# A change to a kernel

A Trainium2 kernel in raw Bass. Each change is traced through the code before it is run; then its result is given, and at the end why.

## The inputs

From the reference program:

~~~python
D_MODEL = 1024
BATCH = 1
SEQ = 256
DEPTH = 2
CHUNK = 64
EPS = 1e-6
NEG_INF = -1e30
MIX_W = D_MODEL
N_HEADS_A = 16
N_KV_A = 2
GROUP_A = N_HEADS_A // N_KV_A
HEAD_DIM_A = MIX_W // N_HEADS_A
WINDOW = 128
WINDOW_CHUNKS = -(-WINDOW // CHUNK)
WIN_KEYS = WINDOW_CHUNKS * CHUNK
N_BUCKETS = 32
MAX_DISTANCE = 128
D_RNN = MIX_W
N_BLOCKS_RG = 8
BLOCK_RG = D_RNN // N_BLOCKS_RG
CONV_W = 4
RG_C = 8.0
N_HEADS_C = 4
DK_C = MIX_W // 2
DV_C = MIX_W
DK_HEAD_C = DK_C // N_HEADS_C
DV_HEAD_C = DV_C // N_HEADS_C
GATE_RANK = 16
GATE_TAU = 16.0
N_BRANCH = 3
D_FF = 2816
N_MOD = 9
IN_SPLITS = (N_HEADS_A * HEAD_DIM_A, N_KV_A * HEAD_DIM_A, N_KV_A * HEAD_DIM_A,
             D_RNN, D_RNN,
             DK_C, DK_C, DV_C, DV_C, GATE_RANK)
IN_WIDTH = sum(IN_SPLITS)
IN_OFFSETS = tuple(int(o) for o in np.cumsum(IN_SPLITS)[:-1])
kernel_name = 'chunk_causal_hybrid_swa_rglru_gla'
~~~

The reference program's inputs, by name, type and shape:

~~~text
x: float32 [1, 256, 1024]
c: float32 [1, 1024]
w_ada: float32 [2, 1024, 9216]
b_ada: float32 [2, 9216]
norm_g: float32 [2, 3, 1024]
w_ff_in: float32 [2, 2, 1024, 5632]
w_ff_out: float32 [2, 2, 2816, 1024]
w_in: float32 [2, 1024, 6416]
qk_norm_g: float32 [2, 2, 64]
attn_sinks: float32 [2, 16]
rel_bias: float32 [32, 16]
conv_w: float32 [2, 4, 1024]
conv_b: float32 [2, 1024]
rg_w: float32 [2, 2, 8, 128, 128]
rg_b: float32 [2, 2, 1024]
rg_lambda: float32 [2, 1024]
gla_wg: float32 [2, 16, 512]
gla_bg: float32 [2, 512]
gla_norm_g: float32 [2, 256]
w_branch: float32 [2, 3, 1024, 1024]
w_gate: float32 [2, 1024, 3072]
b_gate: float32 [2, 3072]
w_out: float32 [2, 1024, 1024]
~~~

## The kernel

This version passes the check below. Parts that the changes do not touch are left out, as marked.

~~~python
from contextlib import ExitStack
import numpy as np
import concourse.bass as bass
from concourse import mybir
F32 = mybir.dt.float32
F32R = mybir.dt.float32r
BF16 = mybir.dt.bfloat16
ACT = mybir.ActivationFunctionType
ALU = mybir.AluOpType
AX = mybir.AxisListType
P = 128
DEPTH = 2
D = 1024
T = 256
C = D // P
FF = 2816
NF = FF // 256
CH = 64
HEADS, HD = 16, 64
# ... lines 20 to 25 left out
NREL = 320
# ... lines 27 to 32 left out
K_L1, K_L2, K_L3, K_OUT = 35, 51, 67, 83
PAIRS = [(kind, b, j) for b, kind, js in ((1, "gate", (0, 1)), (1, "branch", (0, 1)), (1, "gate", (2, 3)), (1, "branch", (2, 3)),
                                          (2, "gate", (0, 1, 2, 3)), (2, "branch", (0, 1, 2, 3))) for j in js]
# ... lines 36 to 42 stand in the diff
PAIR_HALVES = [0, 1, 1, 1, 0, 1, 1, 1, 0, 1, 1, 1, 0, 1, 1, 1]
B_ADA, B_NORM, B_CONVW, B_CONVB, B_RGB, B_LAM, B_GBG, B_GNG, B_GATE, B_QG, B_KG = (
    0, 72, 96, 128, 136, 152, 160, 164, 166, 190, 191)
NPAR = 192
PARAM_LOADS = 12
class Steps:
    def __init__(self, eng, sem):
        self.eng, self.sem, self.n = eng, sem, 0
    def did(self, ins):
        ins.then_inc(self.sem, 1)
        self.n += 1
    def wait(self, back=0):
        self.eng.wait_ge(self.sem, self.n - back)
def ada_slot(a):
    in_mix = 20 <= a % (2 * ADA_BLOCKS) < 32
# ... lines 58 to 63 stand in the diff
    return max((b for b in range(a) if ada_slot(b) == ada_slot(a)), default=None)
def halves_before(table, j):
    return sum(table[:j])
def blocks_closed(table, j):
    return list(range(halves_before(table, j) // 2, halves_before(table, j + 1) // 2))
def build(nc, x, c, w_ada, b_ada, norm_g, w_ff_in, w_ff_out, w_in, qk_norm_g, attn_sinks, rel_bias,
          conv_w, conv_b, rg_w, rg_b, rg_lambda, gla_wg, gla_bg, gla_norm_g, w_branch, w_gate,
          b_gate, w_out, buckets, out):
    ctx = ExitStack()
    with ctx:
        def sb(name, shape, dt=F32):
            return ctx.enter_context(nc.sbuf_tensor(name, [P] + shape, dt))
        def sem(name):
            return ctx.enter_context(nc.semaphore(name))
# ... lines 78 to 83 left out
        hf = sb("hf", [C, T])
        sb("place_h", [32])
        h_hi, h_lo = sb("h_hi", [C, T], F32R), sb("h_lo", [C, T], F32R)
# ... lines 87 to 99 left out
        kk = sb("kk", [2, T])
        vtok = sb("vtok", [2, P])
# ... lines 102 to 104 left out
        qn = t512b[:, :].rearrange("p (a t) -> p a t", a=2)
        sc = scratch[:, 0:1280].rearrange("p (h k) -> p h k", h=4)
        pr = sb("pr", [4, 384])
        prT = scratch[:, 1280:2816].rearrange("p (h k) -> p h k", h=4)
# ... lines 109 to 117 left out
        g_qi, g_qe, g_ki, g_ks = (scratch[:, 256 * n:256 * n + 256] for n in range(4))
        g_v = scratch[:, 1024:1536].rearrange("p (m v) -> p m v", m=2)
        g_ksT = scratch[:, 1536:1792].rearrange("p (m d) -> p m d", m=2)
        g_S = scratch[:, 1792:2560].rearrange("p (n v) -> p n v", n=3)
        g_att = scratch[:, 2560:2688].rearrange("p (m q) -> p m q", m=2)
        g_attm = scratch[:, 2816:3072].rearrange("p (m q) -> p m q", m=2)
# ... lines 124 to 134 left out
        bias = sb("bias", [HEADS, 192])
        ident, ones, halves = sb("ident", [P]), sb("ones", [P]), sb("halves", [P])
        dup = sb("dup", [2, 2, CH])
        eps, tiny = sb("eps", [1]), sb("tiny", [1])
        par, ph = sb("par", [DEPTH, NPAR]), sb("ph", [DEPTH, NPAR])
        sinks = sb("sinks", [DEPTH, HEADS])
        cond = sb("cond", [C])
        mod = sb("mod", [DEPTH, 72])
        ma, ms = sb("ma", [C]), sb("ms", [C])
# ... lines 144 to 147 left out
        xrow = hf[:, :, :].rearrange("p (m a) t -> p m (a t)", m=2)
        crow = scratch[0:C, 512:640]
        tabl = scratch[0:32, 640:656]
        bkt = scratch[0:32, 704:704 + NREL]
        brel = scratch[0:HEADS, 1024:1024 + NREL]
        lu = scratch[:, 1408:1408 + 6 * DEPTH * C].rearrange("p (n k) -> p n k", n=6)
        rel_scratch = nc.dram_tensor("rel_scratch", (HEADS, 16, NREL), F32, kind="Internal").ap()
        ps = ctx.enter_context(nc.psum_tensor("ps", [P, 8, 512], F32))
        y_psum = ps[:, 4:8, 384:512].rearrange("p (t m) q -> p t m q", t=2)
        loaded = [sem(f"slab_loaded{i}") for i in range(RAW)]
        eps_ready, sc_saved, sqa_ready = sem("eps_ready"), sem("scores_saved"), sem("square_ready")
# ... lines 159 to 165 stand in the diff
         max_ready, exp_ready, p_ready, pT_done, pT_act, pT_dve, pv_done, gel_ready, th_ready,
         gx_ready, ta_ready, a_ready, w_ready, root_ready, thrc_ready, rcs_ready, yhi_ready, y_ready,
         yb_ready, qi_ready, att_done, att_saved, att_masked, ksT_done, ksT_saved, gv_saved, kv_done,
         S_ready, o_done, oscaled, oT_done, masks_clear, yc_ready, gth_ready, br_used, ysp_hi,
# ... lines 170 to 176 stand in the diff
             "max_ready exp_ready p_ready pT_done pT_act pT_dve pv_done gelu_ready tanh_ready "
             "gx_ready ta_ready a_ready w_ready root_ready thrc_ready rcs_ready yhi_ready y_ready "
# ... lines 179 to 181 left out
        ada_v = w_ada.rearrange("l (c p) n -> p l c n", p=P)
# ... lines 183 to 193 left out
        def ada_raw(a):
            s = ada_slot(a)
            return eyr[:, 2048 * s:2048 * s + 2048].rearrange("p (c n) -> p c n", c=4)
# ... lines 197 to 204 left out
        def ff_ada(l, f):
            first = ADA_BLOCKS * l + (4 if f == 0 else 16)
            return first, (6 if f == 0 or l + 1 < DEPTH else 2)
        def ff_halves(l, f, j):
            first, blocks = ff_ada(l, f)
            return [2 * first + h for h in range(halves_before(FF_HALVES, j), halves_before(FF_HALVES, j + 1))
                    if h < 2 * blocks]
        def ff_closed(l, f, j):
            first, blocks = ff_ada(l, f)
            return [first + m for m in blocks_closed(FF_HALVES, j) if m < blocks]
        def ff_groups(l, f):
            first, blocks = ff_ada(l, f)
# ... lines 217 to 223 left out
        def pair_halves(l, n):
            first = 2 * (ADA_BLOCKS * l + 10)
# ... lines 226 to 245 left out
        def _(sp):
            def load(p, src, to=None, pair=False):
# ... lines 248 to 250 left out
                to = slab_kn(raw, slot) if to is None else to
# ... lines 252 to 258 left out
                for a in ada_after(p):
                    ada(a)
            def load_rows(p, src):
                load(p, src, slab_rows(raw, p % RAW))
            def ada(a):
                before = ada_previous(a)
                if before is not None:
                    if before in ADA_DIRECT:
                        sp.wait_ge(ada_done, before // 2 + 1)
                    else:
                        sp.wait_ge(ada_weighed, ada_before(before) + 1)
                l, b, q = a // (2 * ADA_BLOCKS), (a // 2) % ADA_BLOCKS, a % 2
# ... lines 271 to 278 stand in the diff
                    sp.dma_start(ada_raw(a)[:, 2 * h:2 * h + 2, :], src[:, 2 * h:2 * h + 2, :]).then_inc(ada_loaded[ada_slot(a)], 16)
            sp.dma_start(crow, c[0, :].rearrange("(r f) -> r f", f=P)).then_inc(c_loaded, 16)
            for m in range(2):
                sp.dma_start(xrow[:, m, :], x[0, m * P:(m + 1) * P, :]).then_inc(x_loaded, 16)
            for a in range(4):
                ada(a)
            load(0, ffi_v[:, 0, 0, :, FF:FF + 256])
            load(1, ffi_v[:, 0, 0, :, 0:256])
            for a in range(4, ADA_START):
                ada(a)
            for l in range(DEPTH):
# ... lines 290 to 295 left out
                def gate(p, b, j):
# ... lines 297 to 348 left out
        def _(pool):
# ... lines 350 to 357 left out
            for n in range(4 * DEPTH):
# ... lines 359 to 365 left out
                for half in range(2):
                    rows = slice(64 * half, 64 * half + 64)
# ... lines 368 to 371 left out
        def _(pe):
            mm = nc.tensor.matmul
# ... lines 374 to 390 left out
            def rows_halves(p, bank, norm):
# ... lines 392 to 394 left out
                for step in range(C + LAG):
                    if step < C:
                        cc = step
                        pe.wait_ge(hhi_ready, C * norm + cc + 1)
# ... lines 399 to 402 left out
                    if step >= LAG:
                        cc = step - LAG
                        pe.wait_ge(h_ready, C * norm + cc + 1)
# ... lines 406 to 409 left out
            def stage_high(slabs, first, end):
                for cc in range(first, end):
                    pe.wait_ge(hhi_ready, cc + 1)
                    for p, bank in slabs:
                        pe.wait_ge(lo_ready, p + 1)
                        for t in range(2):
                            for b in (w_hi, w_lo):
                                mm(ps[:, bank, t * T:(t + 1) * T], slab_kn(b, p % SPLIT)[:, cc, t * P:(t + 1) * P], h_hi[:, cc, :],
                                   start=cc == 0 and b is w_hi and t == 0, stop=False, skip_group_check=True)
            def stage_low(slabs, first, end):
                for cc in range(first, end):
                    pe.wait_ge(h_ready, cc + 1)
                    for p, bank in slabs:
                        for t in range(2):
                            last = mm(ps[:, bank, t * T:(t + 1) * T], slab_kn(w_hi, p % SPLIT)[:, cc, t * P:(t + 1) * P],
                                      h_lo[:, cc, :], start=False, stop=cc == C - 1, skip_group_check=True)
                        if cc == C - 1:
                            last.then_inc(slab_done, 1)
            def by_chunks(p, bank, moving, pieces_ready, before, per):
                pe.wait_ge(lo_ready, p + 1)
                for cc in range(C):
                    if cc % per == 0:
                        pe.wait_ge(pieces_ready, before + cc // per + 1)
                    for t in range(2):
                        w = [slab_kn(b, p % SPLIT)[:, cc, t * P:(t + 1) * P] for b in (w_hi, w_lo)]
                        for q, (a, b) in enumerate(((w[0], moving[0]), (w[0], moving[1]), (w[1], moving[0]))):
# ... lines 436 to 458 stand in the diff
                    mm(ps[:, bank, :], zw[:, 0:P], zw.unsqueeze(1).broadcast_to((P, 2, T)), start=True, stop=True)
            def ada_group(first, blocks, s=0):
                pe.wait_ge(fold_ready, 4)
                pe.wait_ge(ada_folded, folded_before(first + blocks))
                pe.wait_ge(ada_saved, first)
                mm(ps[:, 7, 0:16 * blocks], fold[:, :], ada_part[:, s:s + blocks, :].rearrange("p b n -> p (b n)"),
                   start=True, stop=True).then_inc(ada_done, blocks)
            pe.wait_ge(consts_ready, 3)
            pe.wait_ge(c_loaded, 16)
            nc.tensor.transpose(ps[:, 5, 0:C], crow, ident[0:C, 0:C]).then_inc(c_turned, 1)
            pe.wait_ge(cond_ready, 1)
            pe.wait_ge(x_loaded, 32)
            for b in range(4):
# ... lines 472 to 475 left out
                last.then_inc(x_turned, 1)
            pe.wait_ge(rows_scaled, 2)
            for b in range(4):
# ... lines 479 to 483 left out
                last.then_inc(xr_turned, 1)
            def parameters(l):
                for a in range(2):
                    last = nc.tensor.transpose(ps[:, 3 - l, a * 96:a * 96 + 96], prow[:, l, a, :], ident[0:96, 0:96])
                last.then_inc(turned, 1)
            ada(0)
# ... lines 490 to 500 stand in the diff
                    for cc in range(2):
                        last = nc.tensor.transpose(ps[:, 4 + b, m * T + cc * P:m * T + (cc + 1) * P],
                                                   xT[:, 2 * b + cc, m * P:(m + 1) * P], ident[:, :])
                last.then_inc(turned_out, 1)
            for l in range(DEPTH):
                k0 = SLABS * l
                def sums(norm, *banks):
                    for b in banks:
                        pe.wait_ge(sq_ready, 4 * (norm - 1) + b + 1)
                        for cc in (2 * b, 2 * b + 1):
                            last = mm(ps[:, 0, 0:T], ones[:, :], hf[:, cc, :], start=cc == 0, stop=cc == C - 1)
                    if banks[-1] == 3:
                        last.then_inc(ss_done, 1)
                def lead(p, first_bank, norm, *banks):
                    pe.wait_ge(lo_ready, p + 1)
                    pe.wait_ge(mlo_ready, norm)
                    for cc in range(C):
                        pe.wait_ge(xlo_ready, C * (norm - 1) + cc + 1)
# ... lines 519 to 526 left out
                def ff(f, q):
# ... lines 528 to 547 left out
                            last.then_inc(slab_done, 1)
                    if norm == 0:
# ... lines 550 to 569 stand in the diff
                    for j in range(NF):
                        n = NF * (2 * l + f) + j
                        if j == 0 and norm:
                            pe.wait_ge(lead_scaled, norm)
                            rows_halves(gate_in[1], 4, norm)
                        elif j + 1 < NF:
                            pe.wait_ge(silu_ready, n + 1)
                            product(gate_in[j + 1], 4, (h_hi, h_lo))
                        if j == 8:
                            ada_group(*ff_groups(l, f)[0])
                        if j + 2 == NF:
                            if len(ff_groups(l, f)) > 1:
# ... lines 582 to 587 stand in the diff
                            product(up_in[j + 1], 5, (h_hi, h_lo))
                ff(0, 0)
# ... lines 590 to 592 left out
                for cc in range(C):
                    for q, (a, b) in enumerate(((0, 0), (0, 1), (1, 0))):
                        last = mm(ps[0:16, 6, 0:T + 2], slab_kn((w_hi, w_lo)[a], glr % SPLIT)[:, cc, 0:16],
                                  (xm_hi, xm_lo)[b][:, cc, :], start=cc == 0 and q == 0,
                                  stop=cc == C - 1 and q == 2, skip_group_check=True)
# ... lines 598 to 604 left out
                def turn_p(n):
# ... lines 606 to 608 left out
                    for hh in range(4):
                        for b in range(3):
                            last = nc.tensor.transpose(ps[:, 4 + hh, b * P:(b + 1) * P], pr[:, hh, b * P:(b + 1) * P],
                                                       ident[:, :])
                        last.then_inc(pT_done, 1)
# ... lines 614 to 626 stand in the diff
                    p = k0 + K_L1 + 4 * i
                    if i:
                        pe.wait_ge(gel_ready, n)
                        product(p, q_bank(i), (h_hi, h_lo))
                    if i == 0:
                        pe.wait_ge(kraw_ready, l + 1)
                        for g in range(2):
                            last = mm(ps[:, 7, g * T:(g + 1) * T], dup[:, g, :, :].rearrange("p r d -> p (r d)"), kraw[:, :],
# ... lines 635 to 639 left out
                    if i == 0:
# ... lines 641 to 648 left out
                        mm(ps[:, 6, :], halves[:, :], t512b[:, :], start=True, stop=True).then_inc(kss_done, 1)
                    pe.wait_ge(qsq_ready, n + 1)
                    mm(ps[:, 2, :], halves[:, :], t512a[:, :], start=True, stop=True).then_inc(qss_done, 1)
# ... lines 652 to 659 left out
                    for g in range(2):
                        for t in range(2):
                            last = mm(ps[:, 2 - g, t * T:(t + 1) * T], rgw[:, g, t, :], xc[:, t, :], start=True, stop=True)
# ... lines 663 to 665 left out
                        pe.wait_ge(kk_ready, l + 1)
                    else:
# ... lines 668 to 677 stand in the diff
                        pe.wait_ge(sc_saved, n + 1)
                        values(n - 1)
                def gate(p, b, j):
# ... lines 681 to 684 left out
                    product(p, 2 if b == 0 else j % 2, (h_hi, h_lo))
# ... lines 686 to 692 left out
                def outputs(n):
                    pe.wait_ge(masks_clear, 2 * l + 2)
# ... lines 695 to 707 stand in the diff
                    for vt in range(2):
                        for m in range(2):
# ... lines 710 to 712 left out
                for i in range(4):
# ... lines 714 to 730 left out
                    for m in range(2):
                        if i == 0 and m == 1:
                            turn_p(n + 3)
                        for cc in range(C):
                            w = [slab_kn(b, vc % SPLIT)[:, cc, :] for b in (w_hi, w_lo)]
                            hh = [b[:, cc, m * P:(m + 1) * P] for b in (h_hi, h_lo)]
# ... lines 737 to 752 left out
                    for ch in range(4):
                        rows, m = slice(64 * (ch % 2), 64 * (ch % 2) + 64), ch // 2
# ... lines 755 to 763 left out
                    for ch in range(3):
                        rows, m = slice(64 * (ch % 2), 64 * (ch % 2) + 64), ch // 2
# ... lines 766 to 795 left out
        def _(act):
            steps = Steps(act, act_steps)
            f = nc.scalar.activation
            act.wait_ge(c_turned, 1)
            f(cond[:, :], ps[:, 5, 0:C], ACT.Silu).then_inc(cond_ready, 1)
            act.preload_act_table_set("natural_log_exp_and_others")
            def rows(l, a, r0, src, n, signal):
                act.dma_start(prow[r0:r0 + n, l, a, :], src.rearrange("(r f) -> r f", f=P)).then_inc(signal, 16)
            def parameters(l, signal):
                rows(l, 0, B_ADA, b_ada[l], 72, signal)
                rows(l, 0, B_NORM, norm_g[l].rearrange("a d -> (a d)"), 24, signal)
                rows(l, 1, B_CONVW - 96, conv_w[l].rearrange("a d -> (a d)"), 32, signal)
                rows(l, 1, B_CONVB - 96, conv_b[l], 8, signal)
                rows(l, 1, B_RGB - 96, rg_b[l].rearrange("a d -> (a d)"), 16, signal)
                rows(l, 1, B_LAM - 96, rg_lambda[l], 8, signal)
                rows(l, 1, B_GBG - 96, gla_bg[l], 4, signal)
                rows(l, 1, B_GNG - 96, gla_norm_g[l], 2, signal)
                rows(l, 1, B_GATE - 96, b_gate[l], 24, signal)
                for half in range(2):
                    act.dma_start(prow[94:96, l, 1, half * HD:(half + 1) * HD], qk_norm_g[l, :, :]).then_inc(signal, 16)
                act.dma_start(sinks[:, l, :], attn_sinks[l:l + 1, :].broadcast_to((P, HEADS))).then_inc(signal, 16)
            parameters(0, first_loaded)
            act.wait_ge(x_loaded, 32)
# ... lines 819 to 823 left out
            steps.did(f(ors[:, :], oss[:, :], ACT.Ln, scale=1.0 / D, bias=eps[:, :]))
            steps.wait()
            f(ors[:, :], ors[:, :], ACT.Exp, scale=-0.5).then_inc(rstd_ready, 1)
            act.wait_ge(rstd_ready, 1)
            act.wait_ge(x_turned, 4)
            for m in range(2):
                f(xrow[:, m, :], xrow[:, m, :], ACT.Copy, scale=ors[:, m:m + 1]).then_inc(rows_scaled, 1)
            for b in range(4):
                f(xT[:, 2 * b:2 * b + 2, :].rearrange("p a t -> p (a t)"), ps[:, b, :], ACT.Copy).then_inc(x_ready, 1)
# ... lines 833 to 841 stand in the diff
            for l in range(DEPTH):
                k0 = SLABS * l
                def hi(p, cols=None):
# ... lines 845 to 847 left out
                    if cols is None:
                        f(w_hi[:, p % SPLIT, :], raw[:, p % RAW, :], ACT.Copy).then_inc(hi_ready, 1)
                    else:
                        f(slab_kn(w_hi, p % SPLIT)[:, :, 0:cols], slab_kn(raw, p % RAW)[:, :, 0:cols],
                          ACT.Copy).then_inc(hi_ready, 1)
                def rsqrt(to, sums, n, signal):
                    steps.did(f(to, sums, ACT.Ln, scale=1.0 / n, bias=eps[:, :]))
                    steps.wait()
                    f(to, to, ACT.Exp, scale=-0.5).then_inc(signal, 1)
                def ln_exp():
                    act.preload_act_table_set("natural_log_exp_and_others")
                def shift_column(norm):
                    act.wait_ge(ma_ready, norm)
                    f(xm_hi[:, :, T:T + 2], ms[:, :].unsqueeze(2).broadcast_to((P, C, 2)), ACT.Copy).then_inc(mhi_ready, 1)
                def expand(q, *banks):
                    for b in banks:
                        act.wait_ge(x_ready, 12 * l + 4 * q + b + 1)
                        f(hf[:, 2 * b:2 * b + 2, :], xT[:, 2 * b:2 * b + 2, :], ACT.Square).then_inc(sq_ready, 1)
                        for cc in (2 * b, 2 * b + 1):
                            f(xm_hi[:, cc, 0:T], xT[:, cc, :], ACT.Copy, scale=ma[:, cc:cc + 1]).then_inc(xhi_ready, 1)
# ... lines 868 to 872 left out
                def opening_pieces(s):
                    act.wait_ge(ma_opened, s + 1)
                    act.wait_ge(hf_ready, C)
# ... lines 876 to 883 stand in the diff
                    for cc in range(C):
                        if lead_silu and cc == 5:
                            act.wait_ge(lead_scaled, 3 * l + q)
                            for t in range(2):
                                last = f(t512a[:, t * T:(t + 1) * T], t512a[:, t * T:(t + 1) * T], ACT.Silu, bias=lead_bias[:, t:t + 1])
                            last.then_inc(silu_ready, 1)
                        act.wait_ge(hf_ready, C * (3 * l + q) + cc + 1)
                        f(h_hi[:, cc, :], hf[:, cc, :], ACT.Identity, bias=ms[:, cc:cc + 1]).then_inc(hhi_ready, 1)
                def ff(e, q):
                    gate_in, up_in, down = ff_slabs(l, e)
                    if l == 0 and e == 0:
# ... lines 895 to 910 stand in the diff
                            hi(up_in[0])
                            expand(q, 0, 1, 2, 3)
# ... lines 913 to 920 left out
                    def silu(p):
                        act.wait_ge(slab_done, p + 1)
# ... lines 923 to 928 stand in the diff
                            act.wait_ge(lam_ready, 1)
                            f(lu[:, 1, :], lu[:, 0, :], ACT.Exp, scale=-1.0).then_inc(lam_exp, 1)
                        if l == 0 and e == 0 and 3 <= j < 7:
                            act.wait_ge(rel_stored, 16)
                            for g in (2 * j - 6, 2 * j - 5):
                                spread = bass.AP(tensor=rel_scratch.tensor, offset=127 - 16 * g,
                                                 ap=[[NREL - 1, 16], [16 * NREL, HEADS], [1, 192]])
                                act.dma_start(bias[16 * g:16 * g + 16, :, :], spread).then_inc(bias_loaded, 16)
# ... lines 937 to 944 left out
                        f(hid_h[j % 2], t512b[:, :].rearrange("p (a t) -> p a t", a=2), ACT.Copy).then_inc(hid_hi_ready, 1)
# ... lines 946 to 951 left out
                def ex(to, signal):
                    steps.wait()
                    f(to, to, ACT.Exp, scale=-0.5).then_inc(signal, 1)
# ... lines 955 to 960 left out
                act.wait_ge(lead_scaled, 3 * l + 1)
                f(kraw[:, :], kraw[:, :], ACT.Identity, bias=lead_bias[:, 0:1]).then_inc(kraw_ready, 1)
                f(glrT, glrT, ACT.Identity, bias=lead_bias[0:16, 2:3]).then_inc(glr_saved, 1)
# ... lines 964 to 999 left out
                for i in range(4):
# ... lines 1001 to 1060 left out
                    for t in range(2):
                        for g, to in ((0, thr), (1, thi)):
                            last = f(to[:, t, :], ps[:, 2 - g, t * T:(t + 1) * T], ACT.Tanh, scale=0.5,
                                     bias=ph[:, l, B_RGB + 8 * g + t + i * 2:B_RGB + 8 * g + t + i * 2 + 1])
# ... lines 1065 to 1074 left out
                def gate(p, b, j):
# ... lines 1076 to 1082 left out
                    to = gth if b == 0 else gths[:, j, :]
                    for t in range(2):
                        col = B_GATE + 8 * b + t + j * 2
                        last = f(to[:, t * T:(t + 1) * T], ps[:, 2 if b == 0 else j % 2, t * T:(t + 1) * T], ACT.Tanh,
                                 scale=0.5, bias=ph[:, l, col:col + 1])
# ... lines 1088 to 1132 left out
                for s, (kind, b, j) in enumerate(PAIRS):
# ... lines 1134 to 1141 left out
                    if (kind, b, j) == ("gate", 2, 0):
                        act.wait_ge(yc_ready, 4 * l + 4)
                        act.wait_ge(slab_done, k0 + K_YC)
                        f(y_hi[:, :, :], rcs, ACT.Copy).then_inc(ysp_hi, 1)
                    if kind == "branch" and b == 2 and j > 0:
                        act.wait_ge(br_used, 12 * l + 8 + j)
                        f(h_hi[:, 2 * j - 2:2 * j, :], merged[:, 2 * j - 2:2 * j, :], ACT.Copy).then_inc(merged_hi, 1)
                act.wait_ge(br_used, 12 * l + 12)
                f(h_hi[:, 6:8, :], merged[:, 6:8, :], ACT.Copy).then_inc(merged_hi, 1)
# ... lines 1151 to 1153 left out
            for b in (1, 3):
                act.wait_ge(turned_out, b + 1)
                f(xrow[:, :, b * T:(b + 1) * T], ps[:, 4 + b, :].rearrange("p (m n) -> p m n", m=2), ACT.Copy).then_inc(out_copied, 1)
        @block.vector
        def _(dve):
            steps = Steps(dve, dve_steps)
            tt, ts, stt, cp = (nc.vector.tensor_tensor, nc.vector.tensor_scalar,
# ... lines 1161 to 1170 left out
            dve.wait_ge(consts_ready, 3)
            for g in range(2):
                for r in range(2):
# ... lines 1174 to 1180 stand in the diff
                for cc in range(4):
                    by = cond[:, 4 * q + cc:4 * q + cc + 1]
                    if q == 0 and cc == 0:
                        ins = ts(acc, w[:, cc, :], by, None, ALU.mult)
                    else:
                        if cc == 0:
                            dve.wait_ge(ada_weighed, ada_before(a))
                        else:
                            steps.wait()
                        ins = stt(acc, w[:, cc, :], by, acc, ALU.mult, ALU.add)
                    if cc < 3:
                        steps.did(ins)
                ins.then_inc(ada_weighed, 1)
            def fold_block(a, first):
                b = a // 2
                dve.wait_ge(ada_weighed, ada_before(a + 1))
                if b != first:
                    dve.wait_ge(ada_folded, folded_before(b))
                steps.did(nc.vector.transpose(ada_turned, ada_acc[:, b % 2, :]))
                if b == first:
                    dve.wait_ge(ada_done, first)
                steps.wait()
                nc.vector.tensor_reduce(ada_part[:, b - first, :], ada_turned.rearrange("p (n k) -> p n k", k=32), AX.X,
                                        ALU.add).then_inc(ada_folded, 1)
            def ada_columns(first, blocks):
                dve.wait_ge(ada_done, first + blocks)
                columns = mod[:, :, :].rearrange("p l n -> p (l n)")
                for q in range(4):
                    rows = slice(32 * q, 32 * q + 32)
                    last = cp(columns[rows, 4 * first:4 * first + 4 * blocks],
                              ps[rows, 7, 0:16 * blocks].rearrange("p (n q) -> p n q", q=4)[:, :, q])
                last.then_inc(ada_saved, blocks)
            def ada(b):
                dve.wait_ge(ada_done, b + 1)
                if 0 < b < ADA_START // 2:
                    pairs = mod[:, 0, 0:2 * C].rearrange("p (v k) -> p v k", v=2)
                    if b == 1:
                        cp(pairs[:, 1, 0:4], ps[:, 7, 0:4]).then_inc(ada_saved, 1)
                    else:
                        cp(pairs[:, :, 2 * b:2 * b + 2],
                           ps[:, 6 + b % 2, 0:4].rearrange("p (v k) -> p v k", v=2)).then_inc(ada_saved, 1)
                    return
                at = 4 * (b % ADA_BLOCKS)
                cp(mod[:, b // ADA_BLOCKS, at:at + 4], ps[:, 6 + b % 2, 0:4]).then_inc(ada_saved, 1)
# ... lines 1225 to 1266 left out
            for l in range(DEPTH):
                k0 = SLABS * l
                def lo(p, cols=None):
                    dve.wait_ge(hi_ready, p + 1)
                    if cols is not None:
                        tt(slab_kn(w_lo, p % SPLIT)[:, :, 0:cols], slab_kn(raw, p % RAW)[:, :, 0:cols],
                           slab_kn(w_hi, p % SPLIT)[:, :, 0:cols].bitcast(F32), ALU.subtract).then_inc(lo_ready, 1)
                        return
                    tt(w_lo[:, p % SPLIT, :], raw[:, p % RAW, :], w_hi[:, p % SPLIT, :].bitcast(F32),
                       ALU.subtract).then_inc(lo_ready, 1)
                def b_ada_of(v):
                    return par[:, l, B_ADA + v * C:B_ADA + (v + 1) * C]
                def modulation(norm):
                    m, q = norm // 3, norm % 3
                    dve.wait_ge(ada_saved, ADA_BLOCKS * m + (4 + 6 * q))
# ... lines 1282 to 1284 left out
                    stt(ma[:, :], ma[:, :], 1.0, par[:, m, B_NORM + q * C:B_NORM + (q + 1) * C], ALU.add,
                        ALU.mult).then_inc(ma_ready, 1)
                    dve.wait_ge(mhi_ready, norm)
                    tt(xm_lo[:, :, T:T + 2], ms[:, :].unsqueeze(2).broadcast_to((P, C, 2)), xm_hi[:, :, T:T + 2].bitcast(F32), ALU.subtract).then_inc(mlo_ready, 1)
                def expand_low(norm, *banks):
                    for b in banks:
                        for cc in (2 * b, 2 * b + 1):
                            dve.wait_ge(xhi_ready, C * (norm - 1) + cc + 1)
                            stt(xm_lo[:, cc, 0:T], xT[:, cc, :], ma[:, cc:cc + 1], xm_hi[:, cc, 0:T].bitcast(F32),
                                ALU.mult, ALU.subtract).then_inc(xlo_ready, 1)
                def opening_modulation(s):
                    first, end = STAGES[s]
                    dve.wait_ge(ada_saved, s + 2)
                    dve.wait_ge(par_ready, 1)
                    for to, v in ((ms, 0), (ma, C)):
                        steps.did(tt(to[:, first:end], mod[:, 0, v + first:v + end], par[:, 0, B_ADA + v + first:B_ADA + v + end],
                                     ALU.add))
                    steps.wait()
# ... lines 1303 to 1311 stand in the diff
                        if step == 3 and q != 1 and (l or q):
                            gate_in = ff_slabs(l, q // 2)[0]
                            dve.wait_ge(slab_done, gate_in[0] + 1)
                            cp(lead_bias[:, 0:2], ps[:, 4:6, T])
                            tt(t512a[:, :].rearrange("p (a t) -> p a t", a=2), ps[:, 4:6, 0:T],
                               rstd[:, 0:T].unsqueeze(1).broadcast_to((P, 2, T)), ALU.mult).then_inc(lead_scaled, 1)
                        if step < C:
                            cc = step
                            stt(hf[:, cc, :], xT[:, cc, :], ma[:, cc:cc + 1], rstd[:, 0:T], ALU.mult,
                                ALU.mult).then_inc(hf_ready, 1)
                        if step > 1:
                            cc = step - 2
                            dve.wait_ge(hhi_ready, C * (3 * l + q) + cc + 1)
                            stt(h_lo[:, cc, :], hf[:, cc, :], ms[:, cc:cc + 1], h_hi[:, cc, :].bitcast(F32),
                                ALU.add, ALU.subtract).then_inc(h_ready, 1)
                def gate_column(v, blocks):
                    dve.wait_ge(ada_saved, ADA_BLOCKS * l + blocks)
# ... lines 1329 to 1338 left out
                def ff(e, q):
# ... lines 1340 to 1344 left out
                    else:
                        opening_modulation(0)
                        lo(gate_in[0])
# ... lines 1348 to 1357 stand in the diff
                        opening_low(2)
                        lo(gate_in[1])
                    for j in range(NF):
# ... lines 1361 to 1385 left out
                        if j == 0 and (l or e):
# ... lines 1387 to 1390 left out
                            for t in range(2):
                                half = slice(t * T, (t + 1) * T)
# ... lines 1393 to 1484 left out
                for i in range(4):
                    n = 4 * l + i
                    p = k0 + K_L1 + 4 * i
                    def col(base, t):
# ... lines 1489 to 1575 left out
                def merge(p, b, j):
                    dve.wait_ge(gth_ready, 12 * l + 4 * b + j + 1)
                    dve.wait_ge(slab_done, p + 1)
                    to = merged[:, j * 2:j * 2 + 2, :].rearrange("p a t -> p (a t)")
# ... lines 1580 to 1665 left out
                first, blocks = pair_group(l)
# ... lines 1667 to 1708 left out
~~~

## The check

Each version is built for the chip and then run in the instruction-level simulator with its race detector on. The run must end, and the outputs must be finite and agree with the reference within bounds. A version can fail by a data race, a semaphore race, a deadlock, NaN or inf, wrong values, a read of memory that it has not written, or a refusal by the build. The simulator fills memory that was never written with NaN and refuses most reads of bytes that still belong to an earlier tile.

## Change 1, to the kernel above

~~~diff
--- before.py
+++ after.py
@@ -36,7 +36,7 @@
 K_YC = K_L3 + PAIRS.index(("gate", 2, 0))
 ADA_BLOCKS = 18
 ADA_START = 8
-ADA_DIRECT = (5,)
+ADA_DIRECT = (5, 7)
 STAGES = ((0, 4), (4, 6), (6, 8))
 FF_HALVES = [0, 2, 2, 1, 1, 1, 1, 2, 2, 0, 0]
 LAG = 2
@@ -58,6 +58,8 @@
     return a % 2 if in_mix else a % 4
 def ada_uses(a):
     return sum(ada_slot(b) == ada_slot(a) for b in range(a))
+def ada_arrived(a):
+    return 32 * (ada_uses(a) + 1) - 16 * sum(b <= a and ada_slot(b) == ada_slot(a) for b in ADA_DIRECT)
 def ada_before(a):
     return a - sum(b < a for b in ADA_DIRECT)
 def ada_previous(a):
@@ -159,7 +161,7 @@
         ada_loaded = [sem(f"ada_loaded{i}") for i in range(4)]
         (slab_done, bank_done, hi_ready, lo_ready, ada_weighed, ada_done, ada_saved, act_steps, dve_steps, x_ready,
          sq_ready, ss_done, rstd_ready, hf_ready, hhi_ready, h_ready, silu_ready, hid_made, hid_hi_ready, hid_ready,
-         consts_ready, bias_masked, fold_ready, ada_folded, ma_ready, mhi_ready, mlo_ready, xhi_ready, xlo_ready, lead_scaled, c_loaded, first_loaded, small_loaded, ma_opened, rows_scaled, xr_turned, full_ready, x_loaded, c_turned, turned, x_turned, par_ready, lam_ready, lam_exp,
+         consts_ready, bias_masked, fold_ready, ada_folded, ma_ready, mhi_ready, mlo_ready, xhi_ready, xlo_ready, lead_scaled, c_loaded, first_loaded, small_loaded, ma_opened, rows_scaled, xr_turned, half_loaded, x_loaded, c_turned, turned, x_turned, par_ready, lam_ready, lam_exp,
          cond_ready, rel_saved, rel_stored, bias_loaded, rgw_loaded, rg_done, wg_loaded, alpha_done, kraw_ready, glr_saved,
          v_saved, vrow_saved, v_turned, dup_done, ksq_ready, kss_done, krs_ready, kk_ready, z_ready, l1_ready, cum_ready,
          e_ready, qsq_ready, qss_done, qrs_ready, qn_ready, xcp_ready, xc_ready, scores_done,
@@ -170,7 +172,7 @@
          ysp_ready, merged_hi, merged_split, turned_out, out_copied, out_turned, stored) = (sem(n) for n in (
              "slab_done bank_done hi_ready lo_ready ada_weighed ada_done ada_saved act_steps dve_steps x_ready "
              "sq_ready ss_done rstd_ready hf_ready hhi_ready h_ready silu_ready hid_made hid_hi_ready hid_ready "
-             "consts_ready bias_masked fold_ready ada_folded ma_ready mhi_ready mlo_ready xhi_ready xlo_ready lead_scaled c_loaded first_loaded small_loaded ma_opened rows_scaled xr_turned full_ready x_loaded c_turned turned x_turned par_ready lam_ready lam_exp "
+             "consts_ready bias_masked fold_ready ada_folded ma_ready mhi_ready mlo_ready xhi_ready xlo_ready lead_scaled c_loaded first_loaded small_loaded ma_opened rows_scaled xr_turned half_loaded x_loaded c_turned turned x_turned par_ready lam_ready lam_exp "
              "cond_ready rel_saved rel_stored bias_loaded rgw_loaded rg_done wg_loaded alpha_done kraw_ready glr_saved "
              "v_saved vrow_saved v_turned dup_done ksq_ready kss_done krs_ready kk_ready z_ready l1_ready cum_ready "
              "e_ready qsq_ready qss_done qrs_ready qn_ready xcp_ready xc_ready scores_done "
@@ -271,8 +273,9 @@
                 if a < ADA_START and b > 0:
                     for g in range(2):
                         col = D + 256 * g if b == 1 else D * g + 256 * b
+                        signal = half_loaded if a in ADA_DIRECT and g == 0 else ada_loaded[ada_slot(a)]
                         sp.dma_start(ada_raw(a)[:, :, 256 * g:256 * g + 256],
-                                     ada_v[:, 0, 4 * q:4 * q + 4, col:col + 256]).then_inc(ada_loaded[ada_slot(a)], 16)
+                                     ada_v[:, 0, 4 * q:4 * q + 4, col:col + 256]).then_inc(signal, 16)
                     return
                 src = ada_v[:, l, 4 * q:4 * q + 4, b * 512:(b + 1) * 512]
                 for h in range(2):
@@ -436,23 +439,25 @@
                             last = mm(ps[:, bank, t * T:(t + 1) * T], a, b[:, cc, :], start=cc == 0 and t == 0 and q == 0,
                                       stop=cc == C - 1 and q == 2, skip_group_check=True)
                 last.then_inc(slab_done, 1)
+            def ada_half(b, g):
+                if g == 0:
+                    pe.wait_ge(ada_saved, b - 1)
+                    pe.wait_ge(half_loaded, 16 * ADA_DIRECT.index(2 * b + 1) + 16)
+                else:
+                    pe.wait_ge(ada_loaded[ada_slot(2 * b + 1)], ada_arrived(2 * b + 1))
+                for t in (2 * g, 2 * g + 1):
+                    for cc in range(4):
+                        mm(ps[:, 6 + b % 2, t:t + 1], ada_raw(2 * b + 1)[:, cc, t * P:(t + 1) * P], cond[:, 4 + cc:5 + cc],
+                           start=cc == 0, stop=False, skip_group_check=True)
             def ada(b):
                 direct = 2 * b + 1 in ADA_DIRECT
-                if b >= 2:
+                if b >= 2 and not direct:
                     pe.wait_ge(ada_saved, b - 1)
-                if direct:
-                    pe.wait_ge(ada_loaded[ada_slot(2 * b + 1)], 32 * (ada_uses(2 * b + 1) + 1))
-                else:
-                    pe.wait_ge(ada_weighed, ada_before(2 * b + 2))
+                pe.wait_ge(ada_weighed, ada_before(2 * b + 2))
                 acc = ada_acc[:, b if b < 4 else b % 2, :]
                 for t in range(4):
-                    to, cols = ps[:, 6 + b % 2, t:t + 1], slice(t * P, (t + 1) * P)
-                    if direct:
-                        for cc in range(4):
-                            mm(to, ada_raw(2 * b + 1)[:, cc, cols], cond[:, 4 + cc:5 + cc], start=cc == 0, stop=False)
-                    if direct:
-                        pe.wait_ge(ada_weighed, ada_before(2 * b + 2))
-                    last = mm(to, acc[:, cols], ones[:, 0:1], start=not direct, stop=True)
+                    last = mm(ps[:, 6 + b % 2, t:t + 1], acc[:, t * P:(t + 1) * P], ones[:, 0:1], start=not direct, stop=True,
+                              skip_group_check=direct)
                 last.then_inc(ada_done, 1)
             def stay_busy(bank, times):
                 for _ in range(times):
@@ -490,11 +495,9 @@
             pe.wait_ge(first_loaded, 16 * PARAM_LOADS)
             pe.wait_ge(hf_ready, C)
             parameters(0)
+            stay_busy(0, 6)
             ada(1)
-            pe.wait_ge(small_loaded, 16 * (PARAM_LOADS + 2))
-            parameters(1)
-            mm(ps[0:HEADS, 5, 16:16 + NREL], tabl, bkt, start=True, stop=True).then_inc(turned, 1)
-            stay_busy(0, 8)
+            stay_busy(0, 6)
             def turn_out(b):
                 pe.wait_ge(x_ready, 12 * DEPTH + b + 1)
                 for m in range(2):
@@ -550,20 +553,24 @@
                         gate, up = (gate_in[0], 4), (up_in[0], 5)
                         stage_high((gate,), *STAGES[0])
                         stage_low((gate,), *STAGES[0])
+                        ada_half(2, 0)
+                        stay_busy(0, 4)
+                        ada_half(2, 1)
+                        ada(2)
                         stay_busy(0, 8)
-                        ada(2)
-                        stay_busy(0, 4)
-                        pe.wait_ge(par_ready, 3)
-                        pe.wait_ge(rel_saved, 1)
                         stage_high((up,), *STAGES[0])
                         stage_low((up,), *STAGES[0])
-                        stage_high((gate, up), *STAGES[1])
-                        stay_busy(0, 4)
+                        ada_half(3, 0)
+                        stage_high((gate,), *STAGES[1])
+                        ada_half(3, 1)
                         ada(3)
-                        stay_busy(0, 6)
+                        stage_high((up,), *STAGES[1])
                         stage_low((gate, up), *STAGES[1])
                         stage_high((gate, up), *STAGES[2])
                         stage_low((gate, up), *STAGES[2])
+                        pe.wait_ge(small_loaded, 16 * (PARAM_LOADS + 2))
+                        parameters(1)
+                        mm(ps[0:HEADS, 3, NPAR:NPAR + NREL], tabl, bkt, start=True, stop=True).then_inc(turned, 1)
                     else:
                         lead(gate_in[0], 4, norm, *((3,) if q == 2 else (2, 3)))
                         lead(up_in[0], 6, norm)
@@ -582,6 +589,8 @@
                                 ada_group(*ff_groups(l, f)[1], s=4)
                             pe.wait_ge(hid_made, n + 1)
                             product(up_in[j + 1], 5, (h_hi, h_lo))
+                        if n == 0:
+                            pe.wait_ge(rel_saved, 1)
                         out_block(down[j], j, n + 1, final=j + 1 == NF)
                         if j + 2 < NF:
                             pe.wait_ge(hid_made, n + 1)
@@ -614,13 +623,12 @@
                 def values(n):
                     pe.wait_ge(pT_act, 2 * n + 2)
                     pe.wait_ge(pT_dve, 2 * n + 2)
-                    for hh in range(4):
-                        t, rows = hh // 2, slice(64 * (hh % 2), 64 * (hh % 2) + 64)
+                    for t in range(2):
                         v = slice(64 * t, 64 * t + 64)
-                        first, second = (ps[rows, 4 + 2 * t + m, 384:512] for m in range(2))
-                        mm(first, vtok[:, 0, v], prT[:, hh, 0:P], start=True, stop=True)
-                        mm(second, vtok[:, 0, v], prT[:, hh, P:T], start=True, stop=False)
-                        last = mm(second, vtok[:, 1, v], prT[:, hh, T:3 * P], start=False, stop=True)
+                        for m, half, r in ((1, 0, 0), (0, 0, 1), (1, 1, 0), (1, 0, 1), (0, 0, 0), (1, 1, 1)):
+                            last = mm(ps[64 * r:64 * r + 64, 4 + 2 * t + m, 384:512], vtok[:, half, v],
+                                      prT[:, 2 * t + r, (m + half) * P:(m + half + 1) * P], start=half == 0,
+                                      stop=half == m, skip_group_check=True)
                     last.then_inc(pv_done, 1)
                 for i in range(4):
                     n = 4 * l + i
@@ -668,10 +676,11 @@
                         pe.wait_ge(pT_act, 2 * n)
                         pe.wait_ge(pT_dve, 2 * n)
                     pe.wait_ge(qn_ready, n + 1)
-                    for hh in range(4):
-                        t, rows = hh // 2, slice(64 * (hh % 2), 64 * (hh % 2) + 64)
-                        mm(ps[:, 4 + hh, 0:P], qn[rows, t, 0:P], kk[rows, t, 0:P], start=True, stop=True)
-                        last = mm(ps[:, 4 + hh, P:P + 192], qn[rows, t, P:T], kk[rows, t, 64:T], start=True, stop=True)
+                    for t in range(2):
+                        for to, q, k in ((slice(0, P), slice(0, P), slice(0, P)), (slice(P, P + 192), slice(P, T), slice(64, T))):
+                            for r in range(2):
+                                rows = slice(64 * r, 64 * r + 64)
+                                last = mm(ps[:, 4 + 2 * t + r, to], qn[rows, t, q], kk[rows, t, k], start=True, stop=True)
                     last.then_inc(scores_done, 1)
                     product(p + 3, q_bank(i), (h_hi, h_lo))
                     if i:
@@ -695,13 +704,12 @@
                     pe.wait_ge(att_masked, 2 * n + 2)
                     pe.wait_ge(S_ready, n + 1)
                     for m in range(2):
-                        o = ps[:, 7, m * T:(m + 1) * T]
-                        mm(o, g_attm[:, m, :], g_v[:, m, :], start=True, stop=False, skip_group_check=True)
-                        for ch in (2 * m, 2 * m + 1):
-                            if ch:
-                                rows = slice(64 * (ch % 2), 64 * (ch % 2) + 64)
-                                last = mm(ps[rows, 7, m * T:(m + 1) * T], g_qe[:, ch * CH:(ch + 1) * CH], g_S[:, ch - 1, :],
-                                          start=False, stop=True, skip_group_check=True)
+                        mm(ps[:, 7, m * T:(m + 1) * T], g_attm[:, m, :], g_v[:, m, :], start=m == 0, stop=False,
+                           skip_group_check=True)
+                    for ch in (1, 2, 3):
+                        rows, m = slice(64 * (ch % 2), 64 * (ch % 2) + 64), ch // 2
+                        last = mm(ps[rows, 7, m * T:(m + 1) * T], g_qe[:, ch * CH:(ch + 1) * CH], g_S[:, ch - 1, :],
+                                  start=False, stop=True, skip_group_check=True)
                     last.then_inc(o_done, 1)
                 def turn_output(n):
                     pe.wait_ge(oscaled, n + 1)
@@ -833,9 +841,6 @@
             act.wait_ge(xr_turned, 4)
             for b in range(4):
                 f(hf[:, 2 * b:2 * b + 2, :].rearrange("p a t -> p (a t)"), ps[:, b, :], ACT.Copy).then_inc(hf_ready, 2)
-            parameters(1, small_loaded)
-            act.dma_start(tabl, rel_bias[:, :]).then_inc(small_loaded, 16)
-            act.dma_start(bkt, buckets[:, :]).then_inc(small_loaded, 16)
             act.wait_ge(turned, 1)
             f(par[:, 0, :], ps[:, 3, 0:NPAR], ACT.Copy).then_inc(par_ready, 1)
             act.preload_act_table_set("silu_and_others")
@@ -876,8 +881,6 @@
                     for cc in range(*STAGES[s]):
                         f(h_hi[:, cc, :], hf[:, cc, :], ACT.Identity, scale=ma[:, cc:cc + 1],
                           bias=ms[:, cc:cc + 1]).then_inc(hhi_ready, 1)
-                        f(hf[:, cc, :], hf[:, cc, :], ACT.Identity, scale=ma[:, cc:cc + 1],
-                          bias=ms[:, cc:cc + 1]).then_inc(full_ready, 1)
                 def pieces(q, lead_silu=False):
                     if lead_silu:
                         act.preload_act_table_set("silu_and_others")
@@ -895,16 +898,12 @@
                         hi(gate_in[0])
                         opening_pieces(0)
                         hi(up_in[0])
-                        act.wait_ge(turned, 3)
-                        f(par[:, 1, :], ps[:, 2, 0:NPAR], ACT.Copy).then_inc(par_ready, 1)
-                        f(ph[:, 0, :], ps[:, 3, 0:NPAR], ACT.Copy, scale=0.5)
-                        f(ph[:, 1, :], ps[:, 2, 0:NPAR], ACT.Copy, scale=0.5).then_inc(par_ready, 1)
-                        f(brel, ps[0:HEADS, 5, 16:16 + NREL], ACT.Copy).then_inc(rel_saved, 1)
-                        act.wait_ge(rel_saved, 1)
-                        act.dma_start(rel_scratch[:, :, :], brel.unsqueeze(1).broadcast_to((HEADS, 16, NREL))).then_inc(rel_stored, 16)
+                        parameters(1, small_loaded)
+                        act.dma_start(tabl, rel_bias[:, :]).then_inc(small_loaded, 16)
+                        act.dma_start(bkt, buckets[:, :]).then_inc(small_loaded, 16)
                         opening_pieces(1)
+                        opening_pieces(2)
                         hi(gate_in[1])
-                        opening_pieces(2)
                     else:
                         if e == 0:
                             hi(gate_in[0])
@@ -923,6 +922,13 @@
                         f(t512a[:, :], ps[:, 4, :], ACT.Silu).then_inc(silu_ready, 1)
                     if l == 0 and e == 0:
                         silu(gate_in[0])
+                        act.wait_ge(turned, 3)
+                        f(brel, ps[0:HEADS, 3, NPAR:NPAR + NREL], ACT.Copy)
+                        f(ph[:, 0, :], ps[:, 3, 0:NPAR], ACT.Copy, scale=0.5)
+                        f(par[:, 1, :], ps[:, 2, 0:NPAR], ACT.Copy).then_inc(par_ready, 1)
+                        f(ph[:, 1, :], ps[:, 2, 0:NPAR], ACT.Copy, scale=0.5).then_inc(rel_saved, 1)
+                        act.wait_ge(rel_saved, 1)
+                        act.dma_start(rel_scratch[:, :, :], brel.unsqueeze(1).broadcast_to((HEADS, 16, NREL))).then_inc(rel_stored, 16)
                     for j in range(NF):
                         n = NF * (2 * l + e) + j
                         if l == 0 and e == 0 and j == 2:
@@ -1174,7 +1180,7 @@
                     steps.did(cp(dup[:, g, r, :], ident[:, g * 64:(g + 1) * 64]))
             def weigh(a, stage=None):
                 b, q = a // 2, a % 2
-                dve.wait_ge(ada_loaded[ada_slot(a)], 32 * (ada_uses(a) + 1))
+                dve.wait_ge(ada_loaded[ada_slot(a)], ada_arrived(a))
                 if q == 0 and b >= 4:
                     dve.wait_ge(ada_done, b - 1 if stage is None else stage)
                 acc, w = ada_acc[:, b if b < 4 else b % 2, :], ada_raw(a)
@@ -1303,9 +1309,16 @@
                     stt(ma[:, first:end], ma[:, first:end], 1.0, par[:, 0, B_NORM + first:B_NORM + end], ALU.add,
                         ALU.mult).then_inc(ma_opened, 1)
                 def opening_low(s):
-                    for cc in range(*STAGES[s]):
-                        dve.wait_ge(full_ready, cc + 1)
-                        tt(h_lo[:, cc, :], hf[:, cc, :], h_hi[:, cc, :].bitcast(F32), ALU.subtract).then_inc(h_ready, 1)
+                    first, end = STAGES[s]
+                    for step in range(first, end + 1):
+                        if step < end:
+                            dve.wait_ge(hhi_ready, step + 1)
+                            steps.did(ts(hf[:, step, :], hf[:, step, :], ma[:, step:step + 1], ms[:, step:step + 1],
+                                         ALU.mult, ALU.add))
+                        if step > first:
+                            steps.wait(1 if step < end else 0)
+                            cc = step - 1
+                            tt(h_lo[:, cc, :], hf[:, cc, :], h_hi[:, cc, :].bitcast(F32), ALU.subtract).then_inc(h_ready, 1)
                 def norm(q):
                     dve.wait_ge(rstd_ready, 3 * l + q + 1)
                     for step in range(C + 2):
@@ -1348,10 +1361,9 @@
                         opening_low(0)
                         weigh(4)
                         lo(up_in[0])
-                        weigh(6)
                         ada(2)
                         opening_modulation(1)
-                        weigh(7)
+                        weigh(6)
                         opening_low(1)
                         ada(3)
                         opening_modulation(2)
~~~

### Trace

1. Hunks in order.
- `ADA_DIRECT = (5, 7)`: half-block 7 joins 5 as unweighed.
- `ada_arrived`: new target for `ada_loaded[slot]`.
- `full_ready` is replaced by `half_loaded`.
- SP `ada(a)`: the g == 0 DMA of a direct half-block signals `half_loaded`.
- PE `ada_half`: direct matmuls into bank 6 + b % 2, columns 0..3. `ada(b)` keeps only the accumulator matmul.
- PE opening: `parameters(1)` and the table matmul move after the stages; the table goes to bank 3, columns 192..511.
- `if n == 0: pe.wait_ge(rel_saved, 1)` before `out_block`.
- `values`, the scores and `outputs`: matmul order and start flags.
- ACT: the small loads move, `hf` is no longer rewritten, and the par/ph/brel copies move after `silu(gate_in[0])`.
- DVE: `weigh` uses `ada_arrived`; `opening_low` makes the full `hf`; `weigh(7)` goes.

2. Counts of `ada_loaded`. Half-block 1 (b = 0) adds 32 to slot 1. Half-block 5 (b = 2) adds 16 there and 16 to `half_loaded`. `ada_arrived(5)` = 32 * 2 - 16 = 48, which matches. Slot 3 gives 48 for half-block 7 in the same way. Half-block 9 in slot 1 gives 32 * 3 - 16 = 80, and 48 + 32 = 80. These targets close.

3. Counts of `ada_weighed`. The DVE weighs 0, 1, 2, 3, 4, 6, which is six increments. `ada(3)` waits for `ada_before(8)` = 8 - 2 = 6. `ada(2)` waits for `ada_before(6)` = 5, met by `weigh(4)`. SP reloading slot 3 for half-block 11 takes the direct branch, `ada_done` >= 7 // 2 + 1 = 4. Slot 2 for half-block 10 waits for `ada_before(6) + 1` = 6. No count is short.

4. Can the wait on `half_loaded` be met by the wrong DMA? `ada_half(2, 0)` waits for 16 * 0 + 16 = 16, meant for half-block 5, and `ada_half(3, 0)` waits for 32. Both g == 0 DMAs increment the one semaphore. SP runs `for a in range(4, ADA_START): ada(a)`. Before half-block 7, `before` is 3, which is not direct, so SP waits only for `ada_weighed` >= `ada_before(3) + 1` = 4. That is `weigh(3)`, which waits for slot 3 at 32.

5. Following that chain further: half-blocks 0 to 3 were issued before 5, and `ada_weighed` = 4 says nothing about half-block 5 having landed. SP waits on neither `half_loaded` nor `ada_done` between the two. Half-block 5's first half and half-block 7's first half can therefore be in flight together. The Trainium skill (DMA: Bandwidth & Descriptors) says that a DMA's 16 engines post separately, that completion is not FIFO per issuing engine, and that two in-flight DMAs sharing a semaphore can satisfy the earlier wait too soon. So `half_loaded` >= 16 can be met partly by half-block 7's increments while bytes of `ada_raw(5)` are still missing.

6. Does a later wait repair this? `ada_half(2, 1)` waits on `ada_loaded[1]` >= 48, but the g == 0 matmuls have already been issued, and that semaphore counts the other DMA. The surrounding kernel keeps early waits apart: `ada_loaded` is one semaphore per slot, and `first_loaded` and `small_loaded` are separate on the ACT queue and awaited in full (192 and 224). `half_loaded` is awaited at a partial total with both incrementers unordered. This is a semaphore race.

7. Start flags in `ada_half`: `start=cc == 0` for each t in bank 6. For t = 0 four matmuls leave a sum and a set bit. For t = 1 the first matmul starts again in the same bank on all quadrants. The Trainium skill (PSUM) says that such a start clears the bits of the whole 2 KiB bank over the written quadrants. After t = 3 only column 3 has its bit set.

8. Then `ada(2)` runs `start=not direct`, that is False, on columns 0..3. Columns 0, 1 and 2 have clear bits and are overwritten by the accumulator product, losing half-block 5's share; column 3 accumulates. The old code closed each column before the next start, so it was safe. `ada(3)` in bank 7 repeats the loss. `mod` columns would be wrong, finite, on every schedule. `skip_group_check=True` asks for the group check to be skipped and does not change the bits.

9. `values`: for t, order (m, half, r) = (1,0,0), (0,0,1), (1,1,0), (1,0,1), (0,0,0), (1,1,1). Starts with r = 0 cover quadrants 0 and 1, r = 1 quadrants 2 and 3. Bank 5 + 2t opens r = 0 and finishes it at the third matmul; r = 1 opens fourth and closes sixth. No start hits an open group.

10. `outputs`: bank 7 starts only at m = 0. At m = 1 the columns 256..511 have clear bits after that start, so they overwrite. Chunks 1, 2 and 3 then add. This closes. The reordered scores write the same disjoint regions, each start and stop complete.

11. Moved parameters. `parameters(1)` writes bank 2 columns 0..191 and the table matmul bank 3 columns 192..511. `par` of layer 0 in bank 3 columns 0..191 is data that the table's start leaves alone; only bits clear. ACT waits `turned` >= 3 before reading brel and ph, and `rel_saved` rises on the last copy, after which PE's `out_block` may start. `small_loaded` totals 14 DMAs, 224, as awaited. ACT's loads are issued before `opening_pieces(1)`, and so before its wait for `turned` >= 3. No cycle shows; the left-out DVE waits on `par_ready` cannot be checked.

12. `opening_low(0)`: steps 0..4. The DVE rewrites `hf[:, step]` after `hhi_ready` >= step + 1, so ACT's read is finished. `steps.wait(1)` at step 1 requires the first write; at step 4 `wait(0)` requires the fourth. `ts` with `[P, 1]` pointers is an ordinary form. This closes.

13. Weighing: two faults stand. The shared `half_loaded` is an unordered pair of increments against a partial wait, met at the first direct wait whatever the data. The cleared bits give wrong columns of `mod`, seen only when outputs are compared. The race detector meets the first one earlier, so the forecast is a semaphore race, with wrong values as the next failure if same-queue DMAs were taken as ordered.

Verdict before the run: it fails with a semaphore race (chance of passing: 4 in 100).

### Result

The version failed with a semaphore race.

~~~text
SemaphoreRace: PE (I-1150) waits for semaphore $147 half_loaded >= 16, which can be met by SP (I-71) (incremented it to 16) and also by SP (I-77) (incremented it to 32): on hardware the wait may pass after either.
~~~

## Trying a fix

Step 5: `ada_half(2, 0)` awaits `half_loaded` >= 16; I-71 (half-block 5, to 16) and I-77 (half-block 7, to 32) are unordered. Each direct half-block needs its own semaphore. Steps 7 and 8 hold too: `start=cc == 0` must become one start per bank.

~~~diff
--- before.py
+++ after.py
@@ -160,7 +160,8 @@
         eps_ready, sc_saved, sqa_ready = sem("eps_ready"), sem("scores_saved"), sem("square_ready")
         ada_loaded = [sem(f"ada_loaded{i}") for i in range(4)]
+        half_loaded = [sem(f"half_loaded{i}") for i in range(len(ADA_DIRECT))]
         (slab_done, bank_done, hi_ready, lo_ready, ada_weighed, ada_done, ada_saved, act_steps, dve_steps, x_ready,
          sq_ready, ss_done, rstd_ready, hf_ready, hhi_ready, h_ready, silu_ready, hid_made, hid_hi_ready, hid_ready,
-         consts_ready, bias_masked, fold_ready, ada_folded, ma_ready, mhi_ready, mlo_ready, xhi_ready, xlo_ready, lead_scaled, c_loaded, first_loaded, small_loaded, ma_opened, rows_scaled, xr_turned, half_loaded, x_loaded, c_turned, turned, x_turned, par_ready, lam_ready, lam_exp,
+         consts_ready, bias_masked, fold_ready, ada_folded, ma_ready, mhi_ready, mlo_ready, xhi_ready, xlo_ready, lead_scaled, c_loaded, first_loaded, small_loaded, ma_opened, rows_scaled, xr_turned, x_loaded, c_turned, turned, x_turned, par_ready, lam_ready, lam_exp,
          cond_ready, rel_saved, rel_stored, bias_loaded, rgw_loaded, rg_done, wg_loaded, alpha_done, kraw_ready, glr_saved,
          v_saved, vrow_saved, v_turned, dup_done, ksq_ready, kss_done, krs_ready, kk_ready, z_ready, l1_ready, cum_ready,
@@ -173,5 +174,5 @@
              "slab_done bank_done hi_ready lo_ready ada_weighed ada_done ada_saved act_steps dve_steps x_ready "
              "sq_ready ss_done rstd_ready hf_ready hhi_ready h_ready silu_ready hid_made hid_hi_ready hid_ready "
-             "consts_ready bias_masked fold_ready ada_folded ma_ready mhi_ready mlo_ready xhi_ready xlo_ready lead_scaled c_loaded first_loaded small_loaded ma_opened rows_scaled xr_turned half_loaded x_loaded c_turned turned x_turned par_ready lam_ready lam_exp "
+             "consts_ready bias_masked fold_ready ada_folded ma_ready mhi_ready mlo_ready xhi_ready xlo_ready lead_scaled c_loaded first_loaded small_loaded ma_opened rows_scaled xr_turned x_loaded c_turned turned x_turned par_ready lam_ready lam_exp "
              "cond_ready rel_saved rel_stored bias_loaded rgw_loaded rg_done wg_loaded alpha_done kraw_ready glr_saved "
              "v_saved vrow_saved v_turned dup_done ksq_ready kss_done krs_ready kk_ready z_ready l1_ready cum_ready "
@@ -274,5 +275,6 @@
                     for g in range(2):
                         col = D + 256 * g if b == 1 else D * g + 256 * b
-                        signal = half_loaded if a in ADA_DIRECT and g == 0 else ada_loaded[ada_slot(a)]
+                        direct = a in ADA_DIRECT and g == 0
+                        signal = half_loaded[ADA_DIRECT.index(a)] if direct else ada_loaded[ada_slot(a)]
                         sp.dma_start(ada_raw(a)[:, :, 256 * g:256 * g + 256],
                                      ada_v[:, 0, 4 * q:4 * q + 4, col:col + 256]).then_inc(signal, 16)
@@ -443,5 +445,5 @@
                 if g == 0:
                     pe.wait_ge(ada_saved, b - 1)
-                    pe.wait_ge(half_loaded, 16 * ADA_DIRECT.index(2 * b + 1) + 16)
+                    pe.wait_ge(half_loaded[ADA_DIRECT.index(2 * b + 1)], 16)
                 else:
                     pe.wait_ge(ada_loaded[ada_slot(2 * b + 1)], ada_arrived(2 * b + 1))
@@ -449,5 +451,5 @@
                     for cc in range(4):
                         mm(ps[:, 6 + b % 2, t:t + 1], ada_raw(2 * b + 1)[:, cc, t * P:(t + 1) * P], cond[:, 4 + cc:5 + cc],
-                           start=cc == 0, stop=False, skip_group_check=True)
+                           start=t == 0 and cc == 0, stop=False, skip_group_check=True)
             def ada(b):
                 direct = 2 * b + 1 in ADA_DIRECT
~~~

Each `half_loaded` semaphore now has one incrementer and its wait takes the full 16. The start at t = 0, cc = 0 clears the bank's bits; columns 1 to 3 then overwrite once and add, and `ada(b)` adds the weighed part. One more semaphore is allocated. The main risk is a left-out DVE wait on `par_ready`, which now rises only to 2, or an ordering behind the moved copies. Chance of passing: 77 in 100.

The patched version passed the check.

The run confirms that the two repairs, the separate semaphores and the single start per bank, pass together; neither was tested alone, and the patched version was not run on a chip. The patch cures the race: each direct half-block has its own semaphore, awaited at its full 16. It adds no wait and gives up no overlap, only one more semaphore. The left-out waits on `par_ready` that the forecast feared did not fail. Separate semaphores are one cure and not the only one: by the ordering rule, SP could also have waited for `half_loaded` >= 16 before it issued half-block 7's first half, at the price of an added wait.

## Why change 1 failed

The deciding rule is in the message: a wait must not be one that either of two unordered increments can meet. The Trainium skill's DMA page gives the hardware reason: engines post separately, so a later DMA's increments can fill an earlier wait.

Before the change, PE awaited half-block 5 on its slot's `ada_loaded` at the full total, and SP reloads a slot only after its last use.

On a chip the sharing could do harm: the page reports stale data from it, so PE could multiply bytes of `ada_raw(5)` that have not arrived.

The second fault has its own rule, from the skill's PSUM page: a start clears the written-bits of the whole bank in the quadrants written, so groups left open together there may share only one start. The old code closed each column before it started the next.

The trace in hindsight. Steps 4 to 6 decided the race and hold.

Steps 7 and 8 named a second fault, which holds by the PSUM page's rule. The patched version does not have it, since `start=t == 0 and cc == 0` clears the bank's bits once. No run showed the wrong values: the race stopped the first, and the patch mended both faults at once.

Step 11 left the DVE waits on `par_ready` open as left out. The patched version passes with those parts unchanged, so they do not fail the check.

To carry over. When a change splits a load so that an earlier part can be used sooner, check whether a partial-count wait shares its semaphore with another DMA that may be in flight; if it does, give that DMA its own semaphore, wait for the full total of both, or order the other DMA after the wait or after the increments that the wait counts. When matmul groups in the same quadrants of one PSUM bank are left open together, check that only the first clears the bank's bits.
